# A change to a kernel

A Trainium2 kernel in raw Bass. Each change is traced through the code before it is run; then its result is given, and at the end why.

## The inputs

From the reference program:

~~~python
D_MODEL = 1024
BATCH = 1
SEQ = 256
DEPTH = 2
HEAD_DIM = 64
ROPE_THETA = 10000.0
RET_HEADS = 4
RET_DK = 64
RET_DV = 64
RET_CHUNK = 128
SWA_Q_HEADS = 6
SWA_KV_HEADS = 2
SWA_WINDOW = 128
SWA_BLOCK = 128
MLA_HEADS = 6
MLA_Q_RANK = 384
MLA_KV_RANK = 256
MLA_NOPE = 64
MLA_ROPE = 32
MLA_V = 64
MLA_BLOCK = 128
RET_W = RET_HEADS * RET_DV
SWA_W = SWA_Q_HEADS * HEAD_DIM
MLA_W = MLA_HEADS * MLA_V
D_MIX = RET_W + SWA_W + MLA_W
IN_SIZES = (
    RET_HEADS * RET_DK,
    RET_HEADS * RET_DK,
    RET_W,
    RET_W,
    SWA_Q_HEADS * HEAD_DIM,
    SWA_KV_HEADS * HEAD_DIM,
    SWA_KV_HEADS * HEAD_DIM,
    MLA_Q_RANK,
    MLA_KV_RANK,
    MLA_ROPE,
)
IN_COLS = sum(IN_SIZES)
N_EXPERTS = 16
N_GROUPS = 4
EXPERTS_PER_GROUP = N_EXPERTS // N_GROUPS
TOP_K = 2
D_EXPERT = 256
DEEPNORM_ALPHA = (2 * DEPTH) ** 0.25
DEEPNORM_BETA = (8 * DEPTH) ** -0.25
LN_EPS = 1e-5
RMS_EPS = 1e-6
NEG_INF = -1e30
DEPTH_2 = 1
N_ATTN_HEADS = 8
ATTN_WIDTH = N_ATTN_HEADS * HEAD_DIM
def setup_inputs(seed=0):
    out = dict(first_inputs(seed))
    for name, value in second_inputs(seed + 1).items():
        if name != "x":
            out[name + "_2"] = value
    return out
def setup_inputs(seed=0):
    import zlib
    import numpy as np
    out = dict(_drawn_inputs(seed))
    spreads = {}
    factors = {'ret_gn_w': 8.0,
     'swa_sinks': 8.0,
     'mla_q_norm_w': 5.343,
     'mla_kv_norm_w': 5.265,
     'norm1_g_2': 4.31,
     'conv_b_2': 6.33,
     'b_rg_2': 38.221,
     'b_ig_2': 32.626,
     'q_norm_g_2': 8.0,
     'k_norm_g_2': 8.0,
     'norm2_g_2': 9.439}
    for name, (base, spread) in spreads.items():
        noise = np.random.default_rng([zlib.crc32(name.encode()), seed]).standard_normal(out[name].shape)
        drawn = base * np.exp(spread * noise) if base else spread * noise
        out[name] = __import__('jax').numpy.asarray(drawn.astype(out[name].dtype))
    for name, factor in factors.items():
        out[name] = (out[name] * factor).astype(out[name].dtype)
    return out
~~~

## The kernel

This version passes the check below. Parts that the changes do not touch are left out, as marked.

~~~python
from contextlib import ExitStack
import numpy as np
import concourse.bass as bass
from concourse import mybir
P = 128
SEQ, D, NL = 256, 1024, 2
T = SEQ // P
KD = D // P
HD = 64
RET_H, SWA_H, SWA_KV, MLA_H = 4, 6, 2, 6
Q_RANK, KV_RANK, NOPE, ROPE_D, MLA_VD = 384, 256, 64, 32, 64
DQ = NOPE + ROPE_D
N_EXP, N_GRP, D_EXP = 16, 4, 256
PER_GRP = N_EXP // N_GRP
# ... lines 15 to 26 left out
N_LAT = Q_RANK + KV_RANK + ROPE_D
# ... lines 28 to 76 left out
FIRST_PART, SECOND_PART = slice(0, KD // 2), slice(KD // 2, KD)
# ... lines 78 to 85 left out
LAST_STEP = {(rank, j): n for n, (_, rank, j) in enumerate(STEPS)}
# ... lines 87 to 90 left out
def split_schedule():
    front, late = {n: [] for n in range(-1, N_UNIT)}, {n: [] for n in range(-1, N_UNIT)}
    for j in range(PER_GRP):
        front[3 * j - 1], late[3 * j - 1] = [("A", 0, j)], [("B", 0, j)]
        late[3 * j + 1] = [("D", 0, j)]
    one = 3 * PER_GRP
    for n in range(one - 1, N_UNIT - 1):
        front[n] = [(kind, *STEPS[n + 1][1:]) for kind in "AB"]
        if n > one:
            late[n] = [("D", *STEPS[n - 1][1:])]
    front[N_UNIT - 1] = [("D", *STEPS[n][1:]) for n in (N_UNIT - 2, N_UNIT - 1)]
# ... lines 102 to 112 left out
BLOCK_AT = expert_blocks()
BLOCK_KIND = {b: key for key, b in BLOCK_AT.items()}
BLOCKS = sorted(BLOCK_KIND)
def blocks_used():
    order = []
    for n in range(N_UNIT + 2):
        if n < N_UNIT and LAST_STEP[STEPS[n][1:]] == n:
            order.append(BLOCK_AT["A", *STEPS[n][1:]])
        if n >= 2 and LAST_STEP[STEPS[n - 2][1:]] == n - 2 and STEPS[n - 2][2] < PER_GRP - 1:
            order.append(BLOCK_AT["D", *STEPS[n - 2][1:]])
# ... lines 123 to 125 left out
LAST_IN_WB = "D", LAST_RANK, PER_GRP - 3
def pair_turns():
    held, turns = [None] * N_PAIR, {}
    count = [0] * N_PAIR
    def last_use(b):
# ... lines 131 to 134 left out
        return (n + 2, 2) if kind == "D" else (n, "AB".index(kind))
# ... lines 136 to 156 left out
    for name, bank in jobs:
# ... lines 158 to 160 left out
def tables():
# ... lines 162 to 189 left out
    return {
# ... lines 191 to 202 left out
        "ln_eps": np.full((P, 1), LN_EPS), "rms_eps": np.full((P, 1), RMS_EPS), "one": np.ones((P, 1)), "minus_nth": np.full((P, 1), -1.0 / D),
# ... lines 204 to 209 left out
    def __init__(self, eng, sem, start=0):
        self.eng, self.sem, self.start, self.n = eng, sem, start, 0
# ... lines 212 to 217 left out
def build(nc, a, out):
    ctx = ExitStack()
    with ctx:
        def sb(name, shape):
            return ctx.enter_context(nc.sbuf_tensor(name, shape, F32))
        def sem(name):
            return ctx.enter_context(nc.semaphore(name))
# ... lines 225 to 228 left out
        def over(name, where, word, shape):
            return nc.alloc_sbuf_tensor_at(name, shape, F32R, offset=place[where] + 4 * word)
        tab = sb("tab", [P, TABLE_W])
        X = sb("X", [P, T, D])
        XT = region("XT", [P, KD, SEQ])
        LNB = sb("LNB", [P, 2, D])
        WA = region("WA", [P, 9472])
        WE = region("WE", [P, 12480])
        WB = region("WB", [P, KD * D])
        AC = region("AC", [P, 10240])
        small = sb("small", [P, 1440])
        UNIT = 2048
        W_LAT_END = KD * N_LAT
        E_SLOT = 6240
        WH = [over("WH0", "AC", 0, [P, UNIT]), over("WH1", "AC", 2 * UNIT, [P, UNIT]), over("WH2", "AC", 4 * UNIT, [P, UNIT]),
              over("WH3", "WB", 0, [P, UNIT])]
        WL = [over("WL0", "AC", UNIT, [P, UNIT]), over("WL1", "AC", 3 * UNIT, [P, UNIT]), over("WL2", "WA", W_LAT_END, [P, UNIT]),
              over("WL3", "WB", UNIT, [P, UNIT])]
        XTH = over("XTH", "WA", W_LAT_END + UNIT, [P, KD, SEQ])
        XTL = over("XTL", "WB", 3 * UNIT, [P, KD, SEQ])
        E_DN = [KD * 2 * D_EXP, E_SLOT + KD * 2 * D_EXP]
        PH = [over("PH0", "WE", E_DN[1], [P, KD, 256]), over("PH1", "WB", 2 * UNIT, [P, KD, 256]), over("PH2", "WA", 0, [P, KD, 256])]
        PL = [over("PL0", "WE", E_DN[0], [P, KD, 256]), over("PL1", "WB", UNIT, [P, KD, 256]), over("PL2", "WA", UNIT, [P, KD, 256])]
        AC_LATE = 3840
        QH = [over("QH0", "WA", 0, [P, KD, 256]), over("QH1", "WA", 2 * UNIT, [P, KD, 256]), over("QH2", "AC", AC_LATE, [P, KD, 256])]
        QL = [over("QL0", "WA", UNIT, [P, KD, 256]), over("QL1", "XT", 0, [P, KD, 256]), over("QL2", "AC", AC_LATE + UNIT, [P, KD, 256])]
        BH = [over(f"BH{p}", where, word, [P, UNIT]) for p, (where, word) in enumerate((
            ("AC", 0), ("AC", 2 * UNIT), ("WB", 0), ("WB", 2 * UNIT)))]
        BL = [over(f"BL{p}", where, word, [P, UNIT]) for p, (where, word) in enumerate((
            ("AC", UNIT), ("AC", 3 * UNIT), ("WB", UNIT), ("WB", 3 * UNIT)))]
        X1H, X1L = over("X1H", "AC", 0, [P, T, D]), over("X1L", "AC", UNIT, [P, T, D])
        SEL = over("SEL", "XT", 0, [P, T, N_SLOT * P])
        SELT = over("SELT", "WA", 4 * UNIT, [P, N_SLOT * SEQ])
        SMALL_W = P // 2
        XSA = over("XSA", "WA", 0, [P, 2, KD, 2 * P])
        XSB = over("XSB", "WA", 2 * UNIT, [P, 2, 2, KD, P])
        XSC = AC[:, 4 * UNIT:4 * UNIT + KD * SMALL_W].rearrange("p (k q) -> p k q", k=KD)
        Y = [over(f"Y{g}", "WA", g * UNIT, [P, 2, D]) for g in range(N_GRP)]
        YC = over("YC", "AC", 4 * UNIT, [P, 2, D // 2])
        HTH = [over(f"HTH{s}", "XT", s * 512, [P, 2 * P]) for s in range(2)]
        HTL = [over(f"HTL{s}", "XT", s * 512 + 256, [P, 2 * P]) for s in range(2)]
        HIDH = [over(f"HIDH{s}", "XT", s * 1024, [P, 2, SEQ]) for s in range(2)]
        HIDL = [over(f"HIDL{s}", "XT", s * 1024 + 512, [P, 2, SEQ]) for s in range(2)]
# ... lines 272 to 291 left out
        for s in range(2):
            ar = Arena(WE, s * E_SLOT)
            w_gu.append(ar.take(KD, 2 * D_EXP))
            w_dn.append(ar.take(D_EXP // P, D))
        raw = [WE[:, at:at + UNIT] for s in range(2) for at in (s * E_SLOT, s * E_SLOT + UNIT, s * E_SLOT + 2 * UNIT)]
        hsig = [XT[:, 5 + s, :] for s in range(2)]
        w_gate, w_up = ([w[:, :, n * D_EXP:(n + 1) * D_EXP] for w in w_gu] for n in range(2))
        w_out = Arena(WB).take(KD, D)
        out_raw = WE[:, 0:KD * D]
        OUT_H, OUT_L = over("OUT_H", "WB", 0, [P, KD, D]), over("OUT_L", "WE", 0, [P, KD, D])
        ATT_H, ATT_L = over("ATT_H", "XT", 0, [P, KD, SEQ]), over("ATT_L", "WE", KD * D, [P, KD, SEQ])
        ar = Arena(WA)
        mla_p1, mla_p0, mla_pT = ar.take(MLA_H, SEQ), ar.take(MLA_H, P), ar.take(MLA_H, 3 * P)
        swa_p1, swa_p0, swa_pT = ar.take(SWA_H, SEQ), ar.take(SWA_H, P), ar.take(SWA_H, 3 * P)
        ar = Arena(WB)
        lat_sq, lat_n, lat_rstd = ar.take(5, SEQ), ar.take(5, SEQ), ar.take(2, SEQ)
        w_uq = ar.take(Q_RANK // P, MLA_H, P)
        assert ar.at <= 3 * UNIT
        rope_r = Arena(WB).take(4, SEQ)
        small_hid = [XT[:, 2 * s, 0:P] for s in range(2)]
        column = WA[:, 4 * UNIT:4 * UNIT + N_SLOT * P]
        sig = [Arena(WB, 2 * UNIT + 512 * s).take(512) for s in range(2)]
# ... lines 314 to 324 left out
        assert mla_v_at >= 4 * UNIT
        ret_c, ret_sq = ar.take(T * RET_H, HD), ar.take(T * RET_H, HD)
        ar = Arena(AC)
        st_qT, st_kT, st_v = ar.take(4, SEQ), ar.take(4, SEQ), ar.take(T, 512)
        xl_pad = ar.take(4, SEQ + CONV - 1)
        conv_u, glT, rgT, igT, lruA = (ar.take(4, SEQ) for _ in range(5))
        lruT = Arena(AC, 3 * 1024).take(4, SEQ)
# ... lines 332 to 338 stand in the diff
        stS = tb("decay").rearrange("p (h c) -> p h c", h=ST_GROUP)
        w_bd = sb("w_bd", [P, 2, 4, P])
        ar = Arena(small)
        qn_g, kvn_g, gn_b, sink_b = ar.take(3), ar.take(2), ar.take(256), ar.take(SWA_H)
# ... lines 343 to 387 left out
            return psum_read[bank], n + m + 2
        def bank(name):
            return psum[(in_layer if name in in_layer else in_final)[name][0]]
        def made(name):
            return psum_full[(in_layer if name in in_layer else in_final)[name][0]], 1
        def took(name):
            return psum_read[(in_layer if name in in_layer else in_final)[name][0]], 1
        ident_in, tab_in, router_in, final_in, bd_in = (sem(n) for n in ("ident_in", "tab_in", "router_in", "final_in", "bd_in"))
        wout2_in = sem("wout2_in")
        x_in = [sem(f"x_in{t}") for t in range(T)]
        wup_in, wuq_in, wout_in = sem("wup_in"), sem("wuq_in"), sem("wout_in")
        raw0_in, raw_in = sem("raw0_in"), [sem(f"raw_in{s}") for s in range(2)]
        raw0b_in, first_high, first_low, values_in = sem("raw0b_in"), sem("first_high"), sem("first_low"), sem("values_in")
        RAW_DMAS = (4, 2)
        unit_high, unit_low = ([sem(f"unit_{n}{s}") for s in range(3)] for n in ("high", "low"))
        norms_in, ln1_in, ln2_in = (sem(n) for n in ("norms_in", "ln1_in", "ln2_in"))
        blk_in = [sem(f"blk_in{s}") for s in range(N_RAW)]
# ... lines 405 to 430 left out
        proj_in = [sem(f"proj_in{s}") for s in range(2)]
        proj_high, proj_low = ([sem(f"proj_{n}{s}") for s in range(3)] for n in ("high", "low"))
        rms_rooted, rms_rows = sem("rms_rooted"), sem("rms_rows")
        qk_squared, qk_rstd_ok = sem("qk_squared"), sem("qk_rstd_ok")
        bd_zero, pad_zero, conv_done = sem("bd_zero"), sem("pad_zero"), sem("conv_done")
# ... lines 436 to 441 stand in the diff
        ff_used, relu_done, stored = sem("ff_used"), sem("relu_done"), sem("stored")
        def token(t):
            return slice(t * P, (t + 1) * P)
        def spread(ap, axis, shape):
# ... lines 446 to 466 left out
        def unit_parts(u):
            raw = (w_gate, w_up)[u % 2][u // 2 % 2]
            if u == 0:
                return [(SECOND_PART, slice(0, 256), raw[:, SECOND_PART, 0:256])]
            if u == 2:
                return [(slice(0, KD), slice(0, 160), raw[:, :, 0:160]), (slice(0, KD), slice(160, 176), raw[:, :, 144:160]),
                        (slice(0, KD), slice(176, 192), raw[:, :, 128:144])]
            if u in (6, 7):
                heads = w_gu[1][:, :, 0:3 * P].rearrange("p k (g m d) -> p k m g d", g=2, m=3)
                parts = [(slice(0, KD), slice(i * P, (i + 1) * P), heads[:, :, m]) for i, m in enumerate(((0, 1), (2,))[u - 6])]
                return parts + ([(slice(0, KD), slice(P, 2 * P), w_gu[1][:, :, 3 * P:4 * P])] if u == 7 else [])
            return [(slice(0, KD), slice(0, UNIT_W[u]), raw[:, :, 0:UNIT_W[u]])]
# ... lines 479 to 488 left out
        def _(sp):
            for t in range(T):
                sp.dma_start(X[:, t, :], a["x"][0, t * P:(t + 1) * P, :]).then_inc(x_in[t], 16)
            for l in range(NL):
                w = a["w_in"][bass.ds(l, 1)].rearrange("o (p k) n -> p (o k) n", k=KD)
                sp.wait_ge(raw_free, l + 1)
                for half, landed in enumerate((raw0_in, raw0b_in)):
                    part = slice(half * KD // 2, (half + 1) * KD // 2)
# ... lines 497 to 514 left out
                wo = a["w_out"][bass.ds(l, 1)].rearrange("o (c p) n -> p (o c) n", p=P)
                for u in (7, 8, 9):
                    sp.wait_ge(unit_low[u % 3], projected(l, u))
                for c in OUT_ORDER:
                    sp.dma_start(out_raw.rearrange("p (c n) -> p c n", c=KD)[:, 2 * c:2 * c + 2, :], wo[:, 2 * c:2 * c + 2, :]
                                 ).then_inc(wout_in, 16)
                def load_block(b):
# ... lines 522 to 525 left out
                    if kind == "D":
                        src = a["exp_w_down"][bass.ds(l, 1), e].rearrange("o e (c p) n -> p (o e c) n", p=P)
                        dst = raw[b % N_RAW].rearrange("p (c n) -> p c n", c=2)
                    else:
                        rows = slice(0, KD // 2) if kind == "A" else slice(KD // 2, KD)
# ... lines 531 to 550 left out
                s = proj_slot(2 * p)
                sp.dma_start(w_gu[s], w2[:, :, col:col + 512]).then_inc(proj_in[s], 16)
            wo = a["w_out_2"][0].rearrange("(c p) n -> p c n", p=P)
            sp.wait_ge(*full("gl1", NL))
            sp.dma_start(w_out[:, 0:4, :], wo[:, 0:4, :]).then_inc(wout_in, 16)
            sp.dma_start(w_out[:, 4:6, :], wo[:, 4:6, :]).then_inc(wout2_in, 16)
            sp.wait_ge(*full("v1_rest", NL))
            sp.dma_start(w_out[:, 6:KD, :], wo[:, 6:KD, :]).then_inc(wout2_in, 16)
            def load_up(c, s):
                sp.dma_start(w_gu[s][:, :, 0:FF_CHUNK], a["w_up_2"][0].rearrange("(p k) n -> p k n", k=KD)[
                    :, :, bass.ds(c * FF_CHUNK, FF_CHUNK)]).then_inc(up_in[s], 16)
            def load_ff_down(c, s):
                sp.dma_start(w_dn[s], a["w_down_2"][0].rearrange("(g c p) n -> g p c n", c=2, p=P)[
                    bass.ds(c, 1)].rearrange("g p c n -> p (g c) n")).then_inc(down_in[s], 16)
            for s in range(2):
                load_up(s, s)
# ... lines 567 to 588 left out
        def _(pool):
# ... lines 590 to 592 left out
            for l in range(NL):
                def low_unit(u):
                    pool.wait_ge(unit_high[u % 3], projected(l, u))
                    for rows, cols, raw in unit_parts(u):
                        ins = nc.gpsimd.tensor_tensor(as_raw(QL[u % 3][:, rows, cols], raw), raw,
                                                      as_raw(QH[u % 3][:, rows, cols].bitcast(F32), raw), ALU.subtract)
# ... lines 599 to 624 left out
                for n, c in enumerate(OUT_ORDER):
                    pool.wait_ge(out_high, l * 4 + n + 1)
                    part = slice(2 * c, 2 * c + 2)
                    nc.gpsimd.tensor_tensor(OUT_L[:, part, :], out_raw.rearrange("p (c n) -> p c n", c=KD)[:, part, :],
                                            OUT_H[:, part, :].bitcast(F32), ALU.subtract).then_inc(out_low, 1)
# ... lines 630 to 668 left out
        def _(act):
# ... lines 670 to 688 left out
            def high_proj(u):
# ... lines 690 to 692 left out
                if u < 2:
                    act.wait_ge(*(rested, done_with)[u](BLOCK_AT["D", LAST_RANK, PER_GRP - 3], NL - 1))
# ... lines 695 to 699 left out
            def deviations(l, which):
                for t in range(T):
# ... lines 702 to 706 left out
                    nc.scalar.activation(lrs[:, t, :], lrs[:, t, :], ACT.Ln, bias=tb("ln_eps"), scale=1.0 / D).then_inc(ln_logged, 1)
# ... lines 708 to 717 left out
            for l in range(NL):
                def high_unit(u):
# ... lines 720 to 727 left out
                    for rows, cols, raw in unit_parts(u):
                        ins = nc.scalar.copy(as_raw(QH[u % 3][:, rows, cols], raw), raw)
# ... lines 730 to 752 left out
                turn = slice(NOPE, P)
# ... lines 754 to 800 left out
                def high_out(c):
                    part = slice(2 * c, 2 * c + 2)
# ... lines 803 to 835 left out
                def features_of(n):
                    act.wait_ge(*full(f"x1T{n}", l))
                    nc.scalar.copy(XT[:, 4 * (n % 2):4 * (n % 2) + 4, token(n // 2)], bank(f"x1T{n}")[:, :]).then_inc(*took(f"x1T{n}"))
# ... lines 839 to 898 left out
            def rms_rows_of(n):
                for t in range(T):
                    r, half = rss[:, t:t + 1], rss_half[:, t:t + 1]
                    if n == 0:
                        act.wait_ge(x_ready, NL * T + t + 1)
                        link(nc.scalar.activation(square_out[n], X[:, t, :], ACT.Square, scale=D ** -0.5, accum_out=r))
                        link(nc.scalar.activation(r, r, ACT.Ln, bias=tb("rms_eps")))
                    else:
                        act.wait_ge(*read(f"out{2 * t}", NL))
                        link(nc.scalar.activation(square_out[n][:, 0:512], X[:, t, 0:512], ACT.Square, scale=D ** -0.5, accum_out=half))
                        link(nc.scalar.activation(half, half, ACT.Identity, bias=tb("rms_eps")))
                        act.wait_ge(*read(f"out{2 * t + 1}", NL))
                        link(nc.scalar.activation(square_out[n][:, 0:512], X[:, t, 512:D], ACT.Square, scale=D ** -0.5, accum_out=r))
# ... lines 912 to 1002 left out
            for n in range(2):
                act.wait_ge(*full(f"att{n}", NL))
                nc.scalar.copy(XT[:, 2 * n:2 * n + 2, :], bank(f"att{n}")[:, :]).then_inc(*took(f"att{n}"))
            exp_and_ln()
# ... lines 1007 to 1013 stand in the diff
            rms_rows_of(1)
            high_features("n2T", n2g)
            def chunk_step(m, s, first=False, more_up=True, more_down=True):
                c = 2 * m + s
                if not first:
# ... lines 1019 to 1023 left out
                if more_down:
                    if not first:
                        act.wait_ge(ff_used, c)
                    high_down(3 - s, 1 - s, down_in, m + s + 1)
            chunk_step(0, 0, first=True)
# ... lines 1029 to 1035 left out
        def _(pe):
            def product(dst, pairs, first=True, last=True):
                for n, (lhsT, rhs) in enumerate(pairs):
                    ins = nc.tensor.matmul(dst, lhsT, rhs, start=first and n == 0, stop=last and n == len(pairs) - 1)
                return ins
            def features(w, cols, act_T=None):
                return [(w[:, k, cols], XT[:, k, :]) for k in range(KD)]
            def rows(w, cols, t):
                return [(XT[:, k, token(t)], w[:, k, cols]) for k in range(KD)]
            def split_features(slot, cols):
                parts = []
                for k in range(KD):
                    high, low = WH_up[slot][:, k, cols], WL_up[slot][:, k, cols]
                    parts += [(high, XTH[:, k, :]), (high, XTL[:, k, :]), (low, XTH[:, k, :])]
                return parts
            def split_product(dst, slot, cols):
                parts = split_features(slot, cols)
                for k in range(KD):
                    ins = product(dst, parts[3 * k:3 * k + 3], k == 0, k == KD - 1)
# ... lines 1055 to 1068 left out
            def split_down(slot, n, s, names, l, first, last):
                if first:
                    pe.wait_ge(*free(names[n], l))
                parts, cols = [], slice((n % 2) * 512, (n % 2 + 1) * 512)
                for c in range(2):
                    high, low = HIDH[s][:, c, token(n // 2)], HIDL[s][:, c, token(n // 2)]
                    parts += [(high, WH_dn[slot][:, c, cols]), (high, WL_dn[slot][:, c, cols]), (low, WH_dn[slot][:, c, cols])]
                ins = product(bank(names[n])[:, :], parts, first, last)
                if last:
# ... lines 1078 to 1083 left out
            def transpose_rows(prefix, src, l, ready, n_ready, spare, n_warm):
                for t in range(T):
                    keep_warm(spare, l, n_warm[t])
                    pe.wait_ge(ready, n_ready + (t + 1))
                    for n in range(4):
# ... lines 1089 to 1091 left out
                        for k in (2 * n, 2 * n + 1):
                            c = (k % 2) * SEQ + t * P
                            ins = nc.tensor.transpose(bank(name)[:, c:c + P], src[:, t, k:D:KD], ident)
# ... lines 1095 to 1133 left out
            for l in range(NL):
                transpose_rows("xT", X, l, x_ready, l * T, "lat0", (10, 6) if l else (0, 0))
                def split_tile(dst, u, c0):
                    for k in range(KD):
                        high, low = (w[u % 3][:, k, c0:c0 + P] for w in (QH, QL))
                        ins = product(dst, [(high, XTH[:, k, :]), (high, XTL[:, k, :]), (low, XTH[:, k, :])], k == 0, k == KD - 1)
                    return ins
                def split_rows(dst, u, t, w):
                    high, low = (q[u % 3][:, :, 0:w] for q in (QH, QL))
                    return product(dst, [pair for k in range(KD) for pair in (
                        (XTH[:, k, token(t)], high[:, k, :]), (XTH[:, k, token(t)], low[:, k, :]),
                        (XTL[:, k, token(t)], high[:, k, :]))])
# ... lines 1146 to 1183 left out
                product(tile_of("lat_ssq", 0), [(ones, lat_sq[:, c, :]) for c in range(3)])
                product(tile_of("lat_ssq", 1), [(ones, lat_sq[:, c, :]) for c in (3, 4)]).then_inc(*made("lat_ssq"))
# ... lines 1186 to 1201 left out
                turn = slice(NOPE, P)
# ... lines 1203 to 1208 left out
                for n in range(3):
                    pe.wait_ge(*free(f"mla_q{n}", l))
                    pe.wait_ge(*read("lat2", l))
                    for h in (2 * n, 2 * n + 1):
                        ins = product(tile_of(f"mla_q{n}", h % 2), [(w_uq[:, c, h, :], lat_n[:, c, :]) for c in range(3)])
                    ins.then_inc(*made(f"mla_q{n}"))
                for n in range(3):
                    pe.wait_ge(*free(f"mla_k{n}", l))
                    for h in (2 * n, 2 * n + 1):
                        ins = product(tile_of(f"mla_k{n}", h % 2)[0:NOPE], [
                            (w_ukv[:, c, h * P:h * P + NOPE], lat_n[:, 3 + c, :]) for c in range(2)])
                    ins.then_inc(*made(f"mla_k{n}"))
                for t in range(T):
                    pe.wait_ge(*free(f"mla_v{t}", l))
                    product(bank(f"mla_v{t}")[:, 0:384].rearrange("p (h d) -> p h d", d=MLA_VD), [
                        (lat_n[:, 3 + c, token(t)], w_ukv[:, c, :].rearrange("p (h d) -> p h d", d=P)[:, :, NOPE:P])
# ... lines 1225 to 1231 left out
                for h in range(RET_H):
                    job, part = f"ret_s{h}", slice((h % 2) * HD, (h % 2 + 1) * HD)
# ... lines 1234 to 1258 left out
                def mix_part(n, chunks, first, last, heads_low=None):
                    cols = slice((n % 2) * 512, (n % 2 + 1) * 512)
                    product(bank(f"mix{n}")[:, :], [pair for k in chunks for pair in (
                        (ATT_H[:, k, token(n // 2)], OUT_H[:, k, cols]), (ATT_H[:, k, token(n // 2)], OUT_L[:, k, cols]))], first, False)
                    if heads_low:
                        pe.wait_ge(*heads_low)
                    return product(bank(f"mix{n}")[:, :], [(ATT_L[:, k, token(n // 2)], OUT_H[:, k, cols]) for k in chunks], False, last)
# ... lines 1266 to 1293 left out
                def features_of(t):
                    pe.wait_ge(x1_ready, l * T + t + 1)
                    for n in (2 * t, 2 * t + 1):
                        job = f"x1T{n}"
                        pe.wait_ge(*free(job, l))
                        for k in range(4):
                            ins = nc.tensor.transpose(tile_of(job, k, P), X[:, t, 4 * (n % 2) + k:D:KD], ident)
                        ins.then_inc(*made(job))
                def router_part(t, half):
                    pe.wait_ge(*read(f"x1T{2 * t + half}", l))
                    return product(tile_of("router", t, N_EXP), [(XT[:, k, token(t)], router[:, k, :])
# ... lines 1305 to 1327 left out
                def gather(dst, k, cols):
                    return product(dst, [pair for t in range(T) for pair in (
                        (X1H[:, t, k * P:(k + 1) * P], SEL[:, t, cols]), (X1L[:, t, k * P:(k + 1) * P], SEL[:, t, cols]))])
                def selection_T(n, block, i):
                    return nc.tensor.transpose(tile_of(f"selT{n}", block, P), SEL[:, i % 2, (i // 2) * P:(i // 2 + 1) * P].bitcast(F32), ident)
                def slot_gates(g):
                    at = 2 * P + g * PER_GRP
                    return product(bank("selT2")[:, at:at + PER_GRP], [
# ... lines 1336 to 1338 left out
                for k in range(KD):
                    pe.wait_ge(*free(f"ga{k}", l))
                    gather(bank(f"ga{k}")[:, 0:2 * P], k, slice(0, 2 * P)).then_inc(*made(f"ga{k}"))
# ... lines 1342 to 1345 left out
                for k in range(KD):
                    pe.wait_ge(*free(f"gb{k}", l))
                    gather(bank(f"gb{k}")[:, 0:2 * P + SMALL_W], k, slice(2 * P, 4 * P + SMALL_W)).then_inc(*made(f"gb{k}"))
# ... lines 1349 to 1358 left out
                def unit_up(n):
                    slot, rank, j = STEPS[n]
                    job, last = f"gu{n % 2}", LAST_STEP[rank, j] == n
# ... lines 1362 to 1365 left out
                    for part, kind in enumerate("AB"):
# ... lines 1367 to 1373 left out
                        for k in range(KD // 2):
                            kk = 4 * part + k
                            first, end = kk == 0, kk == KD - 1
                            if slot == SMALL:
                                if n == 0:
                                    pe.wait_ge(small_gathered, l * KD + kk + 1)
                                for c in range(2):
                                    ins = nc.tensor.matmul(bank(job)[c * HD:(c + 1) * HD, 0:2 * P], XSC[:, kk, :], rows[:, k, c],
                                                           start=first, stop=end)
                            else:
                                xh, xl = (XSA[:, x, kk, slot * P:(slot + 1) * P] if slot < 2 else XSB[:, slot - 2, x, kk, :]
                                          for x in range(2))
                                ins = product(bank(job)[:, :], [(xh, high[:, k, :]), (xh, low[:, k, :]), (xl, high[:, k, :])], first, end)
                        if part == 0 and last:
# ... lines 1388 to 1395 left out
                def unit_down(n):
                    slot, rank, j = STEPS[n]
                    jobs, m = SLOT_JOBS[slot]
                    b, first, end = BLOCK_AT["D", rank, j], j == 0, j == PER_GRP - 1
                    pe.wait_ge(*(on_raw if slot == SMALL else rested)(b, l))
                    pe.wait_ge(*read("hT", l, n))
                    if first:
                        for job in jobs:
                            pe.wait_ge(*free(job, l, m))
                    if slot == SMALL:
                        rows = raw[b % N_RAW].rearrange("p (c h n) -> p c h n", c=2, h=2)
                        for c in range(2):
                            for half in range(2):
                                ins = nc.tensor.matmul(bank("sc")[half * HD:(half + 1) * HD, :], small_hid[n % 2][:, c * HD:(c + 1) * HD],
                                                       rows[:, c, half], start=first and c == 0, stop=end and c == 1)
                        if end:
                            ins.then_inc(*made("sc"))
                    else:
                        high, low = (w[pair_of(b)][:, :].rearrange("p (c n) -> p c n", c=2) for w in (BH, BL))
                        for half, job in enumerate(jobs):
                            cols, parts = slice(half * 512, (half + 1) * 512), []
                            for c in range(2):
                                hh, hl = (h[n % 2][:, c * P:(c + 1) * P] for h in (HTH, HTL))
                                parts += [(hh, high[:, c, cols]), (hh, low[:, c, cols]), (hl, high[:, c, cols])]
                            ins = product(bank(job)[:, :], parts, first, end)
# ... lines 1421 to 1424 left out
                def scatter(n, slots, first=False, last=False):
                    t, half = n // 2, n % 2
                    pairs = []
                    for g in slots:
                        to = SELT[:, g * SEQ + t * P:g * SEQ + (t + 1) * P]
                        if g == SMALL:
                            part = slice(half * HD, (half + 1) * HD)
# ... lines 1432 to 1434 left out
                    ins = product(bank(f"y{n}")[:, :], pairs, first, last)
                    if last:
# ... lines 1437 to 1451 left out
                for n in range(2):
                    pe.wait_ge(*free(f"y{n}", l))
                    scatter(n, first_slots + next_slots, first=True)
                hidden_T(N_UNIT - 1)
                unit_down(N_UNIT - 2)
                for n in range(2, 4):
                    pe.wait_ge(*free(f"y{n}", l))
                    ins = scatter(n, first_slots, first=True)
# ... lines 1460 to 1462 left out
                for n in range(2):
                    pe.wait_ge(*read(f"sa{n}", l, 2))
                    scatter(n, last_slot, last=True)
                scatter(3, next_slots)
                for n in range(2, 4):
                    scatter(n, last_slot, last=True)
# ... lines 1469 to 1475 left out
            def project(u):
# ... lines 1477 to 1482 left out
                for c in range(2):
# ... lines 1484 to 1487 left out
                    for k in range(KD):
                        high, low = (w[u % 3][:, k, c * P:(c + 1) * P] for w in (PH, PL))
                        ins = product(tile_of(job, c), [(high, XTH[:, k, :]), (high, XTL[:, k, :]), (low, XTH[:, k, :])],
# ... lines 1491 to 1508 left out
            def values(t):
                for u in (8, 9):
# ... lines 1511 to 1514 left out
                    ins = product(tile_of(job, half), [pair for k in range(KD) for pair in (
                        (XTH[:, k, token(t)], PH[u % 3][:, k, :]), (XTH[:, k, token(t)], PL[u % 3][:, k, :]),
                        (XTL[:, k, token(t)], PH[u % 3][:, k, :]))])
                    if t or u == 9:
                        ins.then_inc(*made(job))
            def z_of(h):
                job, part = f"z{h}", slice((h % 2) * HD, (h % 2 + 1) * HD)
                pe.wait_ge(*free(job, l))
                key_major_scores(bank(job), st_kT[part, h // 2, :], st_qT[part, h // 2, :]).then_inc(*made(job))
            def suffix_of(h):
                job = f"sfx{h}"
                pe.wait_ge(*free(job, l))
                pe.wait_ge(masked_sp, h + 1)
                later, s = tb("later"), stS[:, h % ST_GROUP, :]
                nc.tensor.matmul(bank(job)[:, 0:2 * P], later, s[:, 0:2 * P], start=True, stop=False)
                nc.tensor.matmul(bank(job)[:, P:2 * P], ones, s[:, 2 * P:3 * P], start=False, stop=True)
# ... lines 1531 to 1540 stand in the diff
            for n in range(4):
                head_sums(n)
            project(4)
            for name in ("q0", "q1", "k0", "k1"):
                pe.wait_ge(*read(name, l))
# ... lines 1546 to 1573 left out
            for n in range(4):
                pe.wait_ge(*free(f"out{n}", l))
                if n == 0:
                    pe.wait_ge(*read("att0", l))
                out_part(n, range(2), True, False)
# ... lines 1579 to 1588 stand in the diff
                pe.wait_ge(low_made[s], unit(m))
                pe.wait_ge(*free(f"ff{s}", l, m))
                for c in range(2):
                    ins = split_product(tile_of(f"ff{s}", c), s, slice(c * P, (c + 1) * P))
                ins.then_inc(*made(f"ff{s}"))
            def first_chunk_up():
# ... lines 1595 to 1598 left out
                split_product(tile_of("ff0", 1), 0, slice(P, 2 * P)).then_inc(*made("ff0"))
            def chunk_down(m, s, first=False, last=False):
                pe.wait_ge(low_made[2 + s], unit(m))
                pe.wait_ge(hid_ready, hidden(2 * m + s))
                for n in range(4):
                    ins = split_down(2 + s, n, s, ("m0", "m1", "m2", "m3"), l, first, last)
                if not last:
# ... lines 1606 to 1608 left out
            chunk_down(0, 0, first=True)
# ... lines 1610 to 1614 left out
            chunk_down(N_CHUNK // 2 - 1, 1, last=True)
        @block.vector
        def _(dve):
# ... lines 1618 to 1669 left out
            def softmax_maxima(name, l, link, p1, p0, scale, between=None):
# ... lines 1671 to 1678 left out
                if name == "swa":
# ... lines 1680 to 1682 left out
                    v.tensor_tensor(sk_e, sinks, mx[name], ALU.subtract)
# ... lines 1684 to 1694 left out
            def evacuate(job, dst, l, rows=slice(0, P), w=512):
                dve.wait_ge(*full(job, l))
                v.tensor_copy(dst, bank(job)[rows, 0:w]).then_inc(*took(job))
            def split_hidden(link, s):
                h = sig[s].rearrange("p (a b) -> p a b", b=SEQ)
                link(v.tensor_copy(HIDH[s][:, :, :], h))
                v.tensor_tensor(HIDL[s][:, :, :], h, HIDH[s][:, :, :].bitcast(F32), ALU.subtract).then_inc(hid_ready, 1)
            def low_up(slot, raw, n):
                dve.wait_ge(high_made[slot], n)
                v.tensor_tensor(WL_up[slot], raw, WH_up[slot].bitcast(F32), ALU.subtract).then_inc(low_made[slot], 1)
            def low_down(slot, s, n):
                dve.wait_ge(high_made[slot], n)
                v.tensor_tensor(WL_dn[slot], w_dn[s], WH_dn[slot].bitcast(F32), ALU.subtract).then_inc(low_made[slot], 1)
            def low_proj(u):
                dve.wait_ge(proj_high[u % 3], u // 3 + 1)
                v.tensor_tensor(PL[u % 3][:, :, :], raw_proj(u), PH[u % 3][:, :, :].bitcast(F32), ALU.subtract
# ... lines 1711 to 1718 left out
            for l in range(NL):
                link = Link(dve, dve_link, l * DVE_LINKS)
                def low_unit(u):
                    dve.wait_ge(unit_high[u % 3], projected(l, u))
                    for rows, cols, raw in unit_parts(u):
                        ins = v.tensor_tensor(QL[u % 3][:, rows, cols], raw, QH[u % 3][:, rows, cols].bitcast(F32), ALU.subtract)
                    ins.then_inc(unit_low[u % 3], 1)
                dve.wait_ge(first_high, l + 1)
                v.tensor_tensor(QL[0][:, FIRST_PART, 0:256], w_gate[0][:, FIRST_PART, :], QH[0][:, FIRST_PART, 0:256].bitcast(F32),
                                ALU.subtract).then_inc(first_low, 1)
                for n in range(4):
                    dve.wait_ge(xt_high, l * 4 + n + 1)
                    part = slice(2 * n, 2 * n + 2)
                    v.tensor_tensor(XTL[:, part, :], bank(f"xT{n}")[:, :].rearrange("p (a b) -> p a b", b=SEQ),
                                    XTH[:, part, :].bitcast(F32), ALU.subtract).then_inc(*took(f"xT{n}"))
# ... lines 1734 to 1736 left out
                turn = slice(NOPE, P)
# ... lines 1738 to 1771 left out
                def low_heads(n, job, part):
                    w = (part.stop - part.start) * SEQ
                    dve.wait_ge(att_high, l * 5 + n)
                    v.tensor_tensor(ATT_L[:, part, :], bank(job)[:, 0:w].rearrange("p (a b) -> p a b", b=SEQ),
                                    ATT_H[:, part, :].bitcast(F32), ALU.subtract).then_inc(*took(job))
                def low_sliding():
                    low_heads(1, "swa_o0", slice(2, 4))
                    low_heads(2, "swa_o1", slice(4, 5))
# ... lines 1780 to 1791 left out
                low_heads(3, "ret_oT", slice(0, 2))
                softmax_norm("mla", l, link, mla_p1, mla_p0)
                def low_block(*key):
                    b = BLOCK_AT[key]
                    dve.wait_ge(*rounded(b, l))
                    v.tensor_tensor(BL[pair_of(b)][:, :], raw[b % N_RAW], BH[pair_of(b)][:, :].bitcast(F32), ALU.subtract
# ... lines 1798 to 1800 left out
                low_heads(4, "mla_o0", slice(5, 7))
                low_heads(5, "mla_o1", slice(7, 8))
# ... lines 1803 to 1808 left out
                def features_of(n):
                    dve.wait_ge(*full(f"x1T{n}", l))
                    v.tensor_copy(XT[:, 4 * (n % 2):4 * (n % 2) + 4, token(n // 2)], bank(f"x1T{n}")[:, :].rearrange("p (k q) -> p k q", q=P)
# ... lines 1812 to 1814 left out
                for t in range(T):
                    dve.wait_ge(rows_high, l * T + t + 1)
                    v.tensor_tensor(X1L[:, t, :], X[:, t, :], X1H[:, t, :].bitcast(F32), ALU.subtract).then_inc(rows_low, 1)
# ... lines 1818 to 1859 left out
                for part in (slice(0, 2 * P), slice(2 * P, N_SLOT * P)):
                    for t in range(T):
                        v.tensor_scalar(SEL[:, t, part], column[:, part], token_at[:, t:t + 1], None, ALU.is_equal).then_inc(sel_made, 1)
                for k in range(KD):
                    dve.wait_ge(gathered, l * 2 * KD + k + 1)
                    v.tensor_tensor(XSA[:, 1, k, :], bank(f"ga{k}")[:, 0:2 * P], XSA[:, 0, k, :].bitcast(F32), ALU.subtract
# ... lines 1866 to 1874 left out
                for k in range(KD):
                    dve.wait_ge(gathered, l * 2 * KD + KD + k + 1)
                    v.tensor_tensor(XSB[:, :, 1, k, :], bank(f"gb{k}")[:, 0:2 * P].rearrange("p (g q) -> p g q", g=2),
                                    XSB[:, :, 0, k, :].bitcast(F32), ALU.subtract).then_inc(*took(f"gb{k}"))
# ... lines 1879 to 1892 left out
                def hidden_low(n):
# ... lines 1894 to 1896 left out
                    v.tensor_tensor(HTL[n % 2][:, :], bank("hT")[:, 0:2 * P], HTH[n % 2][:, :].bitcast(F32), ALU.subtract
                                    ).then_inc(*took("hT"))
                def slot_low(slot):
# ... lines 1900 to 1902 left out
                    for half, job in enumerate(jobs):
                        dve.wait_ge(y_high, l * (2 * N_SLOT - 1) + n + half + 1)
                        y = YC[:, :, :] if slot == SMALL else Y[slot][:, :, half * 512:(half + 1) * 512]
                        v.tensor_tensor(y[:, 1, :], bank(job)[:, :], y[:, 0, :].bitcast(F32), ALU.subtract).then_inc(*took(job))
                for n in range(N_UNIT):
                    for key in SPLIT_FRONT[n]:
                        low_block(*key)
                    if n + 1 == N_UNIT:
                        dve.wait_ge(*rested(BLOCK_AT["D", LAST_RANK, PER_GRP - 1], l))
# ... lines 1912 to 1942 left out
            def low_features(prefix, gain, which):
                for n in range(4):
                    dve.wait_ge(xt_high, (NL + which) * 4 + n + 1)
                    for k in (2 * n, 2 * n + 1):
                        ins = v.scalar_tensor_tensor(XTL[:, k, :], bank(f"{prefix}{n}")[:, (k % 2) * SEQ:(k % 2 + 1) * SEQ],
                                                     gain[:, k:k + 1], XTH[:, k, :].bitcast(F32), ALU.mult, ALU.subtract)
# ... lines 1949 to 1980 left out
            def soft_parts(h):
# ... lines 1982 to 1984 left out
                v.scalar_tensor_tensor(stW[:, h, :], z, 0.0, stW[:, h, :], ALU.min, ALU.subtract).then_inc(*took(f"z{h}"))
            def log_weights(h):
                dve.wait_ge(*read(f"z{h}", l))
                dve.wait_ge(*full(f"sfx{h}", l))
                v.tensor_tensor(stW[:, h, :], stW[:, h, :], bank(f"sfx{h}")[:, 0:3 * P], ALU.subtract
# ... lines 1990 to 2022 left out
            link(v.tensor_tensor(gel, gel, glT, ALU.mult))
            dve.wait_ge(lru_sq, 1)
            link(v.scalar_tensor_tensor(igT, igT, 0.5, lruT, ALU.mult, ALU.mult))
            for c in range(4):
# ... lines 2027 to 2032 stand in the diff
                    dve.wait_ge(*full(job, l))
                    v.tensor_tensor(part, part, bank(job)[:, :], ALU.add).then_inc(*took(job))
            dve.wait_ge(*full("att1", l))
            for s in range(2):
# ... lines 2037 to 2062 left out
INPUTS = ["x", "w_in", "ret_gn_w", "swa_sinks", "mla_q_norm_w", "mla_kv_norm_w", "mla_w_uq", "mla_w_ukv", "w_out",
# ... lines 2064 to 2066 left out
def kernel(**inputs):
# ... lines 2068 to 2073 left out
    out = nc.dram_tensor("out", (1, SEQ, D), F32, kind="ExternalOutput").ap()
# ... lines 2075 to 2077 left out
~~~

## The check

Each version is built for the chip and then run in the instruction-level simulator with its race detector on. The run must end, and the outputs must be finite and agree with the reference within bounds. A version can fail by a data race, a semaphore race, a deadlock, NaN or inf, wrong values, a read of memory that it has not written, or a refusal by the build. The simulator fills memory that was never written with NaN and refuses most reads of bytes that still belong to an earlier tile. The race detector takes semaphore waits and drains, with what follows from them, as order. Queue order serves between TensorE's matmuls and transposes, except in the row-tile case below; on another engine it does not order a compute instruction's write after an earlier compute instruction's read, whatever the distance. It also counts as data races, when nothing orders them, two engines on one PSUM bank and 32-partition quadrant, reads included; two matmuls from different row tiles of one tiling mode into one bank and quadrant; and two Pool instructions in which different Q7 cores both read or both write the same 16 partitions, the cores being counted from each operand's start partition. A wait on an engine's compute instruction covers its earlier compute instructions. Most reads of SBUF or PSUM bytes last written under another tensor's name are refused, padding included.

## Change 1, to the kernel above

~~~diff
--- before.py
+++ after.py
@@ -332,7 +332,9 @@
         xn = LNB[:, :, :]
         gel, lruH = LNB[:, 0, :].rearrange("p (a b) -> p a b", b=SEQ), LNB[:, 1, :].rearrange("p (a b) -> p a b", b=SEQ)
         qk_sq, qk_rstd = Arena(WB).take(4, 512), Arena(AC, 4 * 1024 + 4 * (SEQ + CONV - 1)).take(4, 512)
-        square_out = WB[:, 0:D], WA[:, 0:D]
+        OUT2_H, OUT2_L = over("OUT2_H", "WA", 0, [P, 4, D]), over("OUT2_L", "WB", 4 * D, [P, 4, D])
+        LRU_H, LRU_L = over("LRU_H", "WA", W_LAT_END + UNIT, [P, 4, SEQ]), over("LRU_L", "WA", W_LAT_END + UNIT + 4 * SEQ, [P, 4, SEQ])
+        square_out = WB[:, 0:D], WA[:, 4 * D:5 * D]
         ln_square = WA[:, 0:D], AC[:, 0:D]
         centred = [WA[:, (1 + t) * D:(2 + t) * D] for t in range(T)], [XT[:, 4 * t:4 * t + 4, :].rearrange("p k n -> p (k n)") for t in range(T)]
         stW = Arena(WA, 2 * UNIT).take(ST_H, 3 * P)
@@ -436,6 +438,7 @@
         consts2 = sem("consts2")
         log1pd, soft, masked_sp = sem("log1pd"), sem("soft"), sem("masked_sp")
         wexp, w_masked = sem("wexp"), sem("w_masked")
+        out2_high, out2_low, lru_high, lru_low = sem("out2_high"), sem("out2_low"), sem("lru_high"), sem("lru_low")
         lru_la, lru_at, lru_m2, lru_sq, gel_in, gel_t, lru_mix, sp_lam = (
             sem(n) for n in ("lru_la", "lru_at", "lru_m2", "lru_sq", "gel_in", "gel_t", "lru_mix", "sp_lam"))
         up_in, down_in = [sem(f"up_in{s}") for s in range(2)], [sem(f"down_in{s}") for s in range(2)]
@@ -1007,7 +1010,13 @@
             def high_chunk(s, n):
                 act.wait_ge(up_in[s], n * 16)
                 high_up(s, w_gate[s])
+            def high_out2(c):
+                act.wait_ge(wout2_in, (c + 1) * 16)
+                nc.scalar.copy(OUT2_H[:, 2 * c:2 * c + 2, :], w_out[:, 4 + 2 * c:6 + 2 * c, :]).then_inc(out2_high, 1)
+            high_out2(0)
             act.wait_ge(lru_mix, 1)
+            nc.scalar.copy(LRU_H[:, :, :], lruH).then_inc(lru_high, 1)
+            high_out2(1)
             high_down(2, 0, down_in, 1)
             high_chunk(0, 1)
             high_chunk(1, 1)
@@ -1531,10 +1540,18 @@
                 nc.tensor.matmul(bank(job)[:, 2 * P:3 * P], later, s[:, 2 * P:3 * P], start=True, stop=True
                                  ).then_inc(*made(job))
             def out_part(n, chunks, first, last):
-                ins = product(bank(f"out{n}")[:, :], [
-                    ((XT if k < 4 else lruH)[:, k % 4, token(n // 2)], w_out[:, k, (n % 2) * 512:(n % 2 + 1) * 512])
-                    for k in chunks], first, last)
-                if last:
+                product(bank(f"out{n}")[:, :], [(XT[:, k, token(n // 2)], w_out[:, k, (n % 2) * 512:(n % 2 + 1) * 512])
+                                                for k in chunks], first, last)
+            def out_recurrent(n, c):
+                cols, dst = slice((n % 2) * 512, (n % 2 + 1) * 512), bank(f"out{n}")[:, :]
+                chunks = range(2 * c, 2 * c + 2)
+                pe.wait_ge(out2_high, c + 1)
+                product(dst, [(LRU_H[:, k, token(n // 2)], OUT2_H[:, k, cols]) for k in chunks], False, False)
+                pe.wait_ge(out2_low, c + 1)
+                product(dst, [(LRU_H[:, k, token(n // 2)], OUT2_L[:, k, cols]) for k in chunks], False, False)
+                pe.wait_ge(lru_low, 1)
+                ins = product(dst, [(LRU_L[:, k, token(n // 2)], OUT2_H[:, k, cols]) for k in chunks], False, c == 1)
+                if c == 1:
                     ins.then_inc(*made(f"out{n}"))
             for u in range(4):
                 project(u)
@@ -1579,10 +1596,13 @@
                 if n == 0:
                     pe.wait_ge(*read("att1", l))
                 out_part(n, range(2, 4), False, False)
-            pe.wait_ge(wout2_in, 2 * 16)
-            pe.wait_ge(lru_mix, 1)
-            for n in range(4):
-                out_part(n, range(4, KD), False, True)
+            pe.wait_ge(lru_high, 1)
+            for c in range(2):
+                for n in range(2):
+                    out_recurrent(n, c)
+            for n in range(2, 4):
+                for c in range(2):
+                    out_recurrent(n, c)
             transpose_rows("n2T", xn, l, rms_rows, T, "ff0", (0, 8))
             keep_warm("ff0", l, 2)
             def chunk_up(m, s):
@@ -2027,6 +2047,14 @@
                 ins = v.tensor_tensor_scan(lruH[:, c, :], lruA[:, c, :], igT[:, c, :], 0.0, ALU.mult, ALU.add)
             link(ins)
             v.tensor_tensor(lruH, lruH, gel, ALU.mult).then_inc(lru_mix, 1)
+            def low_out2(c):
+                dve.wait_ge(out2_high, c + 1)
+                v.tensor_tensor(OUT2_L[:, 2 * c:2 * c + 2, :], w_out[:, 4 + 2 * c:6 + 2 * c, :],
+                                OUT2_H[:, 2 * c:2 * c + 2, :].bitcast(F32), ALU.subtract).then_inc(out2_low, 1)
+            low_out2(0)
+            dve.wait_ge(lru_high, 1)
+            v.tensor_tensor(LRU_L[:, :, :], lruH, LRU_H[:, :, :].bitcast(F32), ALU.subtract).then_inc(lru_low, 1)
+            low_out2(1)
             def add_rows(prefix, tiles=range(4)):
                 for n in tiles:
                     job, part = f"{prefix}{n}", X[:, n // 2, (n % 2) * 512:(n % 2 + 1) * 512]
~~~

### Trace

1. The diff in order.
 - Buffers: OUT2_H (WA 0, 4096 words), OUT2_L (WB 4096, 4096 words), LRU_H and LRU_L (WA from W_LAT_END + UNIT, 1024 words each). `square_out[1]` moves to WA 4096..5120.
 - Semaphores: out2_high, out2_low, lru_high, lru_low.
 - ACT: `high_out2(0)`, a copy of lruH after `lru_mix`, `high_out2(1)`.
 - PE: `out_part` covers chunks 0..3 only; `out_recurrent` is new. The waits on `wout2_in` for 32 and on `lru_mix` go, and a wait on `lru_high` comes.
 - DVE: `low_out2(0)`, LRU_L, `low_out2(1)` before `add_rows`.

2. Extents. N_LAT = 384 + 256 + 32 = 672, so W_LAT_END = 5376 and LRU_H starts at 7424. It ends at 8448, and LRU_L ends at 9472, exactly the width of WA. OUT2_L ends at 4096 + 4096 = 8192, the width of WB. No buffer leaves its region, and SBUF does not grow.

3. Does OUT2_L destroy raw weights still needed? `w_out = Arena(WB).take(KD, D)` puts chunk 4 at word 4096, so OUT2_L lies word for word on w_out chunks 4..7. For c=0, DVE reads w_out 4..5 and writes the same addresses in the same element order. ACT's read of them precedes through `out2_high`. PE no longer reads chunks 4..7 under w_out. `out2_high` is 1 for c=0 and 2 for c=1, each incremented by ACT's copy. The tensor_tensor has two streams, so the two-port mode that splits a pattern does not apply to it, as the Trainium skill states for VectorE. The in-place subtraction holds.

4. Does OUT2_H overwrite live data in WA 0..4096? PH2 and PL2 occupy it, for units with u % 3 == 2, the last being unit 8 read in `values`. ACT reaches this point after `act.wait_ge(*full(f"att{n}", NL))`. The attention products need the values, and TensorE matmuls complete in program order, so unit 8's reads are over. Whether anything else writes PH2's place later is not visible in the printed lines.

5. Do LRU_H and LRU_L collide with XTH? Both lie on XTH (7424..9472). The last first-norm readers are the projections and values, finished before att. The next XTH write is `high_features("n2T")`, which depends on PE's n2T transposes, issued after all `out_recurrent` products. Those are the last readers of LRU. stW's 384-word rows, if eight heads, end at 7168, below 7424; WL2 ends at 7424. The overlay closes.

6. `square_out[1]` at 4096..5120 lies on the start of stW. `rms_rows_of(1)` waits `read("out0")`, behind PE's completed out0 group and thus behind its stW reads. It also misses OUT2_H, which out2 and out3 may still be reading.

7. XTL (WB 6144..8192) and sig (from WB 4096) also overlap OUT2_L. XTL's new write follows `xt_high` for n2T, and sig's follows an ff product. Both depend on PE work issued after the out products, so they close.

8. lruH and xn share LNB. ACT's lruH read waits `lru_mix` 1. DVE's LRU_L follows `lru_high` 1. Rewriting xn requires the out sums, which require PE past `lru_low`; PE therefore orders both earlier reads. LRU and OUT2 operands are written under their own F32R names before any read, and DVE bitcasts only views of those names.

9. PE order for n=0 and 1: c=0 runs for both banks, then c=1 with last=True and the increment. For n=2 and 3: c=0, then c=1. Every group opens with `out_part(n, range(2), True, False)`, and `out_recurrent` always passes False for first. Each bank receives one `made`. Columns are 512, one bank. ACT issues `high_out2(0)` before `lru_mix`, then `lru_high`, then `high_out2(1)`. DVE issues `low_out2(0)` only after its own `lru_mix`. No cycle appears.

10. Which increments feed `wout2_in`? SP issues `sp.dma_start(w_out[:, 4:6, :], ...).then_inc(wout2_in, 16)`, then `sp.wait_ge(*full("v1_rest", NL))`, then `sp.dma_start(w_out[:, 6:KD, :], ...).then_inc(wout2_in, 16)`. Before the change the printed consumer waited for 2*16, the sum of both, so the mix of the two was harmless. ACT now waits `(c + 1) * 16`: 16 for c=0 and 32 for c=1.

11. Can the value 16 come from something other than the whole first transfer? Between the two DMAs, SP waits only on a PE event, not on the first DMA's completion. `v1_rest` does not depend on w_out chunks 4..5. ACT's own position after att does not help: by then v1_rest is full, so the second DMA can be issued and in flight. Nothing makes ACT's wait finish before that issue.

12. Would one issuing queue order them? The Trainium skill's DMA page says completion is not FIFO per issuing engine, and that two DMAs in flight on one semaphore can meet a lower threshold with increments of the later one. Example: 9 engine increments from the first and 7 from the second give 16, while part of chunks 4..5 has not landed. ACT then copies words of w_out 4..5 with no order against the DMA write. The wait for 32 in `high_out2(1)` is exact, yet comes after the read in `high_out2(0)`.

13. Is there another wait closing c=0? The printed lines of `high_out2` hold only the one wait, and ACT's earlier att waits imply at most `wout_in`-independent PE work, not wout2's first landing. The DMA for chunks 0..3 counts on the separate `wout_in`. The suspicion stands.

14. Weighing: addresses, accumulation, overlays and the other handshakes hold. The fault is the intermediate threshold 16 on a semaphore fed by two unordered DMAs. Its unordered read of w_out 4..5 is the consequence, but the ambiguous wait comes first. The forecast is a semaphore race reported at `wout2_in`.

Verdict before the run: it fails with a semaphore race (chance of passing: 9 in 100).

### Result

The version failed with a semaphore race.

~~~text
SemaphoreRace: Activation (I-2184) waits for semaphore $121 wout2_in >= 16, which can be met by SP (I-946) (incremented it to 16) and also by SP (I-948) (incremented it to 32): on hardware the wait may pass after either.
~~~

## Trying a fix

Steps 10 to 12 found it: I-2184 is the wait for 16 in `high_out2(0)`, I-946 the load of `w_out[:, 4:6, :]`, I-948 that of `w_out[:, 6:KD, :]`. I-948's increment must follow I-946's; a wait on SP supplies that and keeps both counts.

~~~diff
--- before.py
+++ after.py
@@ -559,4 +559,5 @@
             sp.dma_start(w_out[:, 4:6, :], wo[:, 4:6, :]).then_inc(wout2_in, 16)
             sp.wait_ge(*full("v1_rest", NL))
+            sp.wait_ge(wout2_in, 16)
             sp.dma_start(w_out[:, 6:KD, :], wo[:, 6:KD, :]).then_inc(wout2_in, 16)
             def load_up(c, s):
~~~

SP issues the second load only after the first has reached 16, so an increment beyond 16 is ordered after those that ACT's wait counts; 32 still means both. The new wait needs only a load already issued, so it adds no cycle, and no semaphore or space is added. The remaining risk is a fault that the race hid: the overlays on WA and WB rest partly on unprinted lines. The printed orders around them close, which favours a pass. Chance of passing: 85 in 100.

The patched version passed the check.

The run confirms the cure to the checker; the patched version was not run on a chip. The order is needed only while both loads count on one semaphore: separate semaphores would also remove the ambiguity. The patch keeps the whole change but gives up the chance that the second load of `w_out` overlaps the first. The loads that SP issues later stand behind the new wait too.

## Why change 1 failed

An intermediate count on a semaphore shared by DMAs in flight names no one transfer: a later DMA can fill an earlier one's count. The rule is in the message and in the Trainium skill's DMA page. Before the change the PE's single wait for `2 * 16` protected these lines, because only both full increments give it.

A run on a chip could read stale words: the page reports stale data observed on trn2 from such sharing.

The trace in hindsight. The forecast was right. Step 10 found the threshold on the shared semaphore; steps 11 and 12 decided the case and hold.

Step 5 rested on a guess, "if eight heads", since the value of ST_H is left out. Step 4 left open whether anything else writes PH2's place later. The patched version keeps the overlays and handshakes of steps 3 to 9, and its pass settles those doubts for the checker.

To carry over. When a change splits one wait for the sum of several DMAs into waits at intermediate counts, check that every increment a wait does not count is ordered after that wait or after the increments it counts, or give the DMAs that are waited for apart separate semaphores.
